# A change to a kernel

A Trainium2 kernel in Tile. Each change is traced through the code before it is run; then its result is given, and at the end why.

## The inputs

From the reference program:

~~~python
D_MODEL = 1024
BATCH = 1
SEQ = 512
DEPTH = 2
CHUNK = 64
Q_BLOCK = 128
PLE_DIM = 256
RMS_EPS = 1e-6
SB_HEADS = 8
SB_HEAD_DIM = 64
SB_WIDTH = SB_HEADS * SB_HEAD_DIM
DA_HEADS = 4
DA_HEAD_DIM = 64
DA_V_DIM = 2 * DA_HEAD_DIM
DA_QK_WIDTH = DA_HEADS * 2 * DA_HEAD_DIM
DA_WIDTH = DA_HEADS * DA_V_DIM
ROPE_THETA = 500000.0
ROPE_DIM = DA_HEAD_DIM // 4
N_GROUPS = 4
EXPERTS_PER_GROUP = 8
N_EXPERTS = N_GROUPS * EXPERTS_PER_GROUP
TOP_K = 2
EXPERT_HIDDEN = 256
MOE_BLOCK = 256
IN_SIZES = (SB_WIDTH, SB_WIDTH, SB_WIDTH, DA_QK_WIDTH, DA_QK_WIDTH, DA_WIDTH, D_MODEL, D_MODEL)
IN_WIDTH = sum(IN_SIZES)
IN_OFFSETS = tuple(int(o) for o in np.cumsum(IN_SIZES)[:-1])
DEPTH_2 = 1
HEAD_DIM = 64
SCALE = HEAD_DIM ** -0.5
NEG_INF = -1e30
EPS = 1e-6
A_GROUPS = ((128, 1), (512, 4), (2048, 16))
A_HEADS_PER_GROUP = 4
A_HEADS = A_HEADS_PER_GROUP * len(A_GROUPS)
A_WIDTH = A_HEADS * HEAD_DIM
A_OUT = A_HEADS_PER_GROUP * HEAD_DIM
LRU_WIDTH = D_MODEL // 2
LRU_C = 8.0
def setup_inputs(seed=0):
    out = dict(first_inputs(seed))
    for name, value in second_inputs(seed + 1).items():
        if name != "x":
            out[name + "_2"] = value
    return out
def setup_inputs(seed=0):
    import zlib
    import numpy as np
    out = dict(_drawn_inputs(seed))
    spreads = {}
    factors = {'b_router_group': 3.354,
     'g_ple': 14.838,
     'lru_ba_2': 42.466,
     'lru_bx_2': 8.0,
     'b_router_expert': 2.726}
    for name, (base, spread) in spreads.items():
        noise = np.random.default_rng([zlib.crc32(name.encode()), seed]).standard_normal(out[name].shape)
        drawn = base * np.exp(spread * noise) if base else spread * noise
        out[name] = jnp.asarray(drawn.astype(out[name].dtype))
    for name, factor in factors.items():
        out[name] = (out[name] * factor).astype(out[name].dtype)
    return out
~~~

## The kernel

This version passes the check below. Parts that the changes do not touch are left out, as marked.

~~~python
import math
from contextlib import ExitStack
import numpy as np
import concourse.bass as bass
import concourse.tile as tile
from concourse import mybir
from concourse.bass import ds
F32 = mybir.dt.float32
F32R = mybir.dt.float32r
BF16 = mybir.dt.bfloat16
I32 = mybir.dt.int32
AF = mybir.ActivationFunctionType
OP = mybir.AluOpType
AX = mybir.AxisListType
PSUM = bass.MemoryType.PSUM
S, D = 512, 1024
EPS = 1e-6
NEG = -1e30
MAGIC = 12582912.0
EARLY = dict(then=0, rope=-30, cut=20, norm=0, trans=0, route=0, fold=0, y=0, gather=0, hs=0, dma=0)
RAW, WHL, NWU = 4, 6, 6
LM, LH, LF = 1, 1, 3
ROPE_FREQ = (1.0, 0.1939227432012558, 0.03760603070259094, 0.007292664609849453, 0.0014142135623842478,
             0.00027424818836152554, 5.3182957344688475e-05, 1.0313385246263351e-05)
ROPE_SWAP = [(i + 8) % 16 if i < 16 else i for i in range(32)]
CONST = {}
def _const_array():
    cols = []
    pos = 0
    def put(name, a):
        nonlocal pos
        a = np.asarray(a, np.float32)
        cols.append(a)
        CONST[name] = (pos, a.shape[1])
        pos += a.shape[1]
# ... lines 36 to 42 left out
    put("iota", np.tile(np.arange(256), (128, 1)))
    put("slot", i[:, None] + 128 * np.arange(18)[None, :])
    put("down4", np.tile([4, 3, 2, 1], (128, 1)))
    put("down8", np.tile(np.arange(8, 0, -1), (128, 1)))
    put("d64", np.tile(1984 - 64 * np.arange(32), (128, 1)))
    put("e64", np.tile(64 * np.arange(32), (128, 1)))
# ... lines 49 to 59 left out
def _bucket(d):
    if d < 16:
        return max(d, 0)
    big = np.log(np.float32(d) / np.float32(16)) / np.float32(math.log(2048 / 16)) * np.float32(16)
    return min(16 + int(big), 31)
REL = {}
# ... lines 66 to 79 left out
CONST_ARRAY = _const_array()
REL_ARRAY = _rel_array()
class Kern:
    def __init__(self, ctx, tc, A, out, dbg=None, stop=None):
        self.tc, self.nc, self.A, self.out = tc, tc.nc, A, out
        self.dbg, self.stop = dbg or {}, stop
        self.n = 0
        self.const = ctx.enter_context(tc.tile_pool(name="const", bufs=1))
        self.sb = ctx.enter_context(tc.tile_pool(name="sb", bufs=1))
        self.ps = ctx.enter_context(tc.tile_pool(name="ps", bufs=1, space=PSUM))
        self.dr = ctx.enter_context(tc.tile_pool(name="dr", bufs=1, space=bass.MemoryType.DRAM))
        self.ph, self.padded = None, set()
        ctx.callback(lambda: self.ph.close())
        self.phase("mix")
    PHASES = {"mix": dict(tmp=9, g=4, f16=2, reset=1), "moe": dict(y=1, gs=2, g=5, X=2, hid=2, wu=NWU)}
    def phase(self, name):
        if self.ph is not None:
            self.ph.close()
        self.ph = ExitStack()
        self.n += 1
        self.phsb = self.ph.enter_context(self.tc.tile_pool(name=f"{name}{self.n}", bufs=1, reuse_waits="tile"))
        self.phbufs, self.phname = dict(self.PHASES[name]), name
        self.padded = {x for x in self.padded if not x[0]}
    def ring(self, tag, shape, dt, skip=0):
        if tag == "raw":
            return self.t(tag, shape, dt, bufs=RAW)
        o = skip // 4
        t = self.t(tag, [128, 1152], dt, bufs=WHL)[:, o:o + int(np.prod(shape[1:]))]
        return t if len(shape) == 2 else t.rearrange({3: "p (a b) -> p a b", 4: "p (a b c) -> p a b c"}[len(shape)],
                                                     **dict(zip("ab", shape[1:-1])))
    PADS = {("sb", "q"): 320, ("sb", "raw"): 192, ("mix", "tmp"): 64, ("mix", "f16"): 256, ("mix", "g"): 320, ("moe", "g"): 128}
    def t(self, tag, shape, dt=F32, bufs=None):
        self.n += 1
        pad = self.PADS.get((self.phname if tag in self.phbufs else "sb", tag), 0)
        if pad and (tag in self.phbufs, tag) not in self.padded:
            self.padded.add((tag in self.phbufs, tag))
            pool = self.phsb if tag in self.phbufs else self.sb
            self.nc.gpsimd.memset(pool.tile([128, pad // 4], F32, name=f"pad_{self.n}")[:, 0:1], 0.0)
        if tag in self.phbufs:
            return self.phsb.tile(shape, dt, tag=tag, name=f"{tag}_{self.n}", bufs=self.phbufs[tag])
        return self.sb.tile(shape, dt, tag=tag, name=f"{tag}_{self.n}", bufs=bufs)
    BUFS = {"q": 12, "o": 8}
    def F4(self, shape, dt=F32, tag="tmp"):
        return self.t(tag, shape, dt, bufs=self.BUFS.get(tag))
    def small(self, shape, dt=F32):
        return self.t("small", shape, dt, bufs=16)
    def pst(self, tag, shape, bufs):
        self.n += 1
        return self.ps.tile(shape, F32, tag=tag, name=f"{tag}_{self.n}", bufs=bufs)
    def mmps(self, shape):
        return self.pst("mm", shape, 2)
    def cst(self, shape, dt=F32, name=None):
        self.n += 1
        return self.const.tile(shape, dt, name=f"c_{name or ''}{self.n}")
    def consts(self):
        nc = self.nc
        keep = CONST["keep"][1]
        c = self.cst([128, keep], name="all")
        nc.sync.dma_start(c, self.A["const"][:, 0:keep])
        self.c = {k: c[:, a:a + w] for k, (a, w) in CONST.items() if a < keep}
        self.ident = self.c["ident"]
# ... lines 141 to 153 left out
        self.before = self.cst([128, 128], BF16, name="before")
        nc.vector.tensor_copy(self.before, c["before"])
        self.onesb = self.cst([128, 128], BF16, name="onesb")
        nc.vector.tensor_scalar(self.onesb, c["nones"], -1.0, None, op0=OP.mult)
    def rope_tables(self):
# ... lines 159 to 165 left out
        self.trig = self.dr.tile([128, 2, S], F32, name="trig")
# ... lines 167 to 172 left out
        for o, q, add in ((cs[:, 0], 0.0, 0.0), (cs[:, 1], 0.25, math.pi / 2)):
# ... lines 174 to 186 left out
    def copyH(self, o, i, eng, scale=1.0):
        nc = self.nc
        if eng == "act":
            nc.scalar.activation(o, i, AF.Copy, scale=scale)
        elif isinstance(scale, float) and scale == 1.0:
            nc.vector.tensor_copy(o, i)
        else:
            nc.vector.tensor_scalar(o, i, scale, None, op0=OP.mult)
    def subL(self, o, i, h, eng, scale=1.0):
        nc = self.nc
        h = h.bitcast(F32)
        e = nc.gpsimd if eng == "pool" else nc.vector
        if not (isinstance(scale, float) and scale == 1.0):
            self.nc.vector.scalar_tensor_tensor(o, i, scale, h, op0=OP.mult, op1=OP.subtract)
        else:
            e.tensor_sub(o, i, h)
    def wload(self, src, a, b, eH="act", eL="dve", skip=0):
        raw = self.ring("raw", [128, a, b], F32)
        for d, ap in src:
            self.nc.sync.dma_start(raw if d is None else raw[:, :, d], ap)
        return self.wcut(raw, a, b, eH, eL, skip)
    def early(self, what):
        return self.tc.high_priority(EARLY[what])
    def wcut(self, raw, a, b, eH="act", eL="dve", skip=0):
        h, l = (self.ring("wh", [128, a, b], F32R, skip) for _ in range(2))
        with self.early("cut"):
            self.copyH(h, raw, eH)
            self.subL(l, raw, h, eL)
        return h, l
    def wk(self, w, c0, kh):
        return [(None, w[:, c0:c0 + 256].rearrange("(p k) c -> p k c", k=8)[:, kh * 4:kh * 4 + 4])]
    def wn(self, w, c0, kh):
        return [(None, w[kh * 512:kh * 512 + 512, c0:c0 + 256].rearrange("(k p) c -> p k c", p=128))]
    def mm3(self, ps, aH, aL, bH, bL, first, last):
        mm = self.nc.tensor.matmul
        mm(ps, aH, bH, start=first, stop=False, skip_group_check=True)
        mm(ps, aH, bL, start=False, stop=False, skip_group_check=True)
        mm(ps, aL, bH, start=False, stop=last, skip_group_check=True)
    def mm3_heads(self, z, q, k, qs, n, last=True):
        for i, (x, y) in enumerate(((0, 0), (0, 1), (1, 0))):
            for m in range(2):
                r = slice(64 * m, 64 * m + 64)
                self.nc.tensor.matmul(z[:, m, :n], q[r, x, qs], k[r, y, :n], start=i == 0, stop=last and i == 2,
                                      skip_group_check=True)
    def load_x(self, src, between=()):
        xs = []
        for tt in range(4):
            x = self.F4([128, D], tag="q")
            self.nc.sync.dma_start(x, src[tt * 128:(tt + 1) * 128, :])
            xs.append(x)
            if tt < len(between):
                between[tt]()
        return xs
    def bcast(self, src, n):
        return bass.AP(tensor=src.tensor, offset=src.offset, ap=[[0, 128], [1, n]])
    def gbcast(self, g):
        t = self.F4([128, D])
        self.nc.sync.dma_start(t, self.bcast(g, D))
        return t
# ... lines 246 to 260 left out
    def squares(self, x, c, out):
        self.nc.scalar.activation(self.t("reset", [128, 256]), x[:, c * 256:c * 256 + 256], AF.Square,
                                  accum_out=out)
# ... lines 264 to 278 left out
    def scale_rows(self, h, x, r, gb):
        self.nc.vector.scalar_tensor_tensor(h.rearrange("t k p -> t p k"), x.rearrange("t (p k) -> t p k", k=8), r,
                                            gb.rearrange("t (p k) -> t p k", k=8), op0=OP.mult, op1=OP.mult)
    def stats(self, xs):
        ss = self.t("ss", [128, 4, 4], bufs=1)
        return ss, lambda c, tt: self.squares(xs[tt], c, ss[:, tt, c:c + 1])
    def two_norms(self, xs, g1, g2, dst):
# ... lines 286 to 289 left out
        hs = []
        def then(c, tt):
            cs = slice(c * 256, c * 256 + 256)
            nc.gpsimd.tensor_mul(ps[tt][:, cs], xs[tt][:, cs], b1[:, cs])
            self.squares(xs[tt], c, ss[:, tt, 0, c:c + 1])
            self.squares(ps[tt], c, ss[:, tt, 1, c:c + 1])
            if c == 3:
                s = self.small([128, 2])
                nc.vector.reduce_sum(s, ss[:, tt], axis=AX.X)
                nc.vector.scalar_tensor_tensor(s[:, 1:2], s[:, 0:1], EPS, s[:, 1:2], op0=OP.mult, op1=OP.add)
                h = self.F4([128, 8, 128])
                self.scale_rows(h, ps[tt], self.rstd(s[:, 1:2], D, eps=EPS * EPS), b2)
                hs.append(h)
                nc.scalar.activation(xs[tt], ps[tt], AF.Copy, scale=self.rstd(s[:, 0:1], D))
                nc.sync.dma_start(dst[tt * 128:tt * 128 + 128, :], xs[tt])
        return then, hs
    def transpose_h(self, h, tt, hT):
        nc = self.nc
        ps = self.pst("z", [128, 8, 128], 2)
        sl = slice(tt * 128, (tt + 1) * 128)
        with self.early("trans"):
            for i in range(8):
                nc.tensor.transpose(ps[:, i, :], h[:, i, :], self.ident)
            for half, o in enumerate(hT):
                p = ps[:, half * 4:half * 4 + 4]
                nc.scalar.activation(o[:, 0, :, sl], p, AF.Copy)
                nc.vector.tensor_sub(o[:, 1, :, sl], p, o[:, 0, :, sl].bitcast(F32))
    def new_hT(self):
        return [self.t("f16", [128, 2, 4, S], F32R) for _ in range(2)]
    def norm_T(self, xs, g, gb=None, then=None, ss=None, hs=None, lag=1):
        if hs is None:
            gb = self.gbcast(g) if gb is None else gb
# ... lines 322 to 324 left out
        for tt in range(4):
# ... lines 326 to 331 left out
        return hT
    def hk(self, hT, k, hl, sl=slice(None)):
        return hT[k // 4][:, hl, k % 4, sl]
    def proj_f(self, hT, w, c0, eL="dve"):
        ps = [self.mmps([128, S]) for _ in range(2)]
        for kh in range(2):
            wc = self.wload(self.wk(w, c0, kh), 4, 256, eL=eL)
            for mt in range(2):
                sl = slice(mt * 128, (mt + 1) * 128)
                for k in range(4):
                    self.mm3(ps[mt], wc[0][:, k, sl], wc[1][:, k, sl], hT[kh][:, 0, k], hT[kh][:, 1, k],
                             kh == 0 and k == 0, kh == 1 and k == 3)
        return ps
    def split_ps(self, o, ps, scale=1.0, eL="dve"):
        self.copyH(o[:, 0], ps, "act", scale)
        self.subL(o[:, 1], ps, o[:, 0], eL, scale)
    def tanh_half(self, o, i):
        self.last_tanh = self.nc.scalar.activation(o, i, AF.Tanh, scale=0.5)
    def after(self, ins, first):
        self.tc.add_manual_dep(ins.ins, first.ins.name, mybir.DependencyInfo(
            mybir.DependencyClass.NoSync, mybir.DependencyReason.DATA), reason="activation tables")
    def log_table(self, behind):
        self.pre = self.nc.scalar.preload_act_table_set("natural_log_exp_and_others")
        self.after(self.pre, behind)
    def dump(self, name, ap):
        if name in self.dbg:
            self.nc.sync.dma_start(self.dbg[name], ap)
    def dump_f(self, name, tiles):
        if name in self.dbg:
            for i, o in enumerate(tiles):
                t = self.F4([128, S])
                self.nc.vector.tensor_add(t, o[:, 0].bitcast(F32), o[:, 1].bitcast(F32))
                self.nc.sync.dma_start(self.dbg[name][i * 128:(i + 1) * 128], t)
    def proj_qk(self, hT, w, cols, scale, rope=False):
        nc = self.nc
        r = []
# ... lines 368 to 409 left out
    def all_of(self, f, *a):
        r = []
        for _ in f(*a, r):
            pass
        return r
    def sb_mask(self, e, n):
        e = e[:, :, n - 128:n]
        self.nc.gpsimd.affine_select(out=e, in_=e, pattern=[[0, 2], [-1, 128]],
                                     compare_op=OP.is_gt, fill=0.0, base=0, channel_multiplier=1)
    def weigh(self, po, v, vc, w):
        nk = w[0].shape[1]
        for x, y in ((0, 0), (1, 0), (0, 1)):
            for kt in range(nk):
                self.nc.tensor.matmul(po, v[kt // 2][:, x, kt % 2, vc], w[y][:, kt, :], start=x + y + kt == 0,
                                      stop=y == 1 and kt == nk - 1, skip_group_check=True)
# ... lines 425 to 506 left out
        for tt in range(4):
# ... lines 508 to 511 left out
        for tt in range(4):
# ... lines 513 to 516 left out
    def lam(self, l, lam_init):
# ... lines 518 to 530 left out
        return s[:, 0:1], g
    def add_out(self, xs, lhs, w, cfn, then=None):
        nc = self.nc
        for c in range(4):
# ... lines 535 to 545 left out
    def mix(self, l, x_src, xs, gb=None, ss=None):
# ... lines 547 to 572 left out
        def gate(c):
            g = [self.F4([128, 2, S], tag="g") for _ in range(2)]
            for i in range(2):
                for mt, ps in enumerate(self.proj_f(hT, w, 3072 + i * 1024 + c * 256)):
                    self.tanh_half(g[mt][:, i], ps)
            return g
# ... lines 579 to 609 left out
        xs = self.load_x(x_src)
        self.add_out(xs, mg, A["w_o"][l], self.wn, self.router(l, xs))
        return xs
    def router(self, l, xs):
# ... lines 614 to 628 left out
        hs = []
# ... lines 630 to 633 left out
        pz = None
        todo = []
        def turn(c, tt):
# ... lines 637 to 642 left out
            if tt == 3 or c == 3 and tt == 1:
                sl = slice(0, S) if c < 3 else slice(tt * 128 - 128, tt * 128 + 128)
                o = xT[c // 2][:, :, c % 2 * 2:c % 2 * 2 + 2, sl]
                nc.scalar.activation(o[:, 0], pz[:, :, sl], AF.Copy)
                nc.vector.tensor_sub(o[:, 1], pz[:, :, sl], o[:, 0].bitcast(F32))
                todo.append((3, lambda: logits(c, sl, o)))
        def logits(c, sl, o):
            for j in range(2):
                self.mm3(lt[:, sl], wrs[:, 0, 2 * c + j], wrs[:, 1, 2 * c + j], o[:, 0, j], o[:, 1, j],
                         c == 0 and j == 0, c == 3 and j == 1)
        def then(c, tt):
            nonlocal todo
            now = [f for n, f in todo if n == 1]
            todo = [(n - 1, f) for n, f in todo if n > 1]
            for f in now:
                f()
            todo.append((1, lambda: turn(c, tt)))
            if c == 3 and tt == 3:
                while todo:
                    todo.sort(key=lambda x: -x[0])
                    todo.pop()[1]()
            cs = slice(c * 256, c * 256 + 256)
            turned = lambda a: a.rearrange("t (p k) -> t p k", k=8)
            nc.gpsimd.tensor_mul(xg[tt][:, :, c * 32:c * 32 + 32].rearrange("t k p -> t p k"), turned(xs[tt][:, cs]),
                                 turned(gb[:, cs]))
            self.squares(xs[tt], c, ss[:, tt, c:c + 1])
            if c == 3:
                s = self.small([128, 1])
                nc.vector.reduce_sum(s, ss[:, tt], axis=AX.X)
                self.rstd(s, D, r[:, tt:tt + 1])
                hs.append([self.F4([128, 8, 128], F32R, "o") for _ in range(2)])
                if tt < 2:
                    self.copyH(hs[tt][0], xg[tt], "act", r[:, tt:tt + 1])
                    self.subL(hs[tt][1], xg[tt], hs[tt][0], "dve", r[:, tt:tt + 1])
        return then
    def moe_route(self, l, xs):
        A, nc = self.A, self.nc
        v = nc.vector
        lt, r, hs, xg = self.routed
        rel = self.rel_parts if l == 0 else None
        R = self.F4([128, 1024], tag="g")
        R2 = self.F4([128, 1024], tag="g")
        off = [0, 0]
        def cut(n, which=0):
            t = (R, R2)[which][:, off[which]:off[which] + n]
            off[which] += n
            assert off[which] <= 1024
            return t
# ... lines 691 to 695 left out
        for tt in (2, 3):
            self.after(nc.scalar.activation(hs[tt][0], xg[tt], AF.Copy, scale=r[:, tt:tt + 1]), first)
        ps = self.mmps([128, 4, 36])
        for tt in range(4):
# ... lines 700 to 711 left out
        def first_max(x, mx, n, wt, tmp, oh):
            v.tensor_tensor(tmp, x, b4(mx, n), op=OP.is_equal)
            v.tensor_mul(tmp, tmp, wt[:, None, :].to_broadcast([128, 4, n]))
            m2 = c4()
            v.reduce_max(m2, tmp, axis=AX.X)
            v.tensor_tensor(oh, tmp, b4(m2, n), op=OP.is_equal)
# ... lines 718 to 720 left out
        pr = cut(128).rearrange("p (t g e) -> p t g e", t=4, g=4)
# ... lines 722 to 730 left out
        E = cut(256, 1).rearrange("p (i t g e) -> p i t g e", i=2, t=4, g=4)
# ... lines 732 to 736 left out
        cp = self.mmps([128, 2, 4, 32])
        mm = nc.tensor.matmul
        mm(cp[:, 0], self.before, Eb, start=True, stop=False, skip_group_check=True)
        for tt in range(3):
            mm(cp[:, 0, tt + 1:], self.onesb, Eb[:, tt:tt + 1, :].to_broadcast([128, 3 - tt, 32]), start=False,
               stop=tt == 2, skip_group_check=True)
        for tt in range(4):
            mm(cp[:, 1, 0], self.onesb, Eb[:, tt], start=False, stop=tt == 3, skip_group_check=True)
        e64 = self.c["e64"]
        nb, oe, dl = cut(32, 1), self.t("oe", [128, 32], bufs=1), cut(32, 1)
        v.tensor_scalar(nb, cp[:, 1, 0], 1.0 / 64, -1.0 / 64 - 31.5 / 64, op0=OP.mult, op1=OP.add)
        v.tensor_scalar(nb, nb, MAGIC, MAGIC, op0=OP.add, op1=OP.subtract)
        v.tensor_scalar(nb, nb, 0.0, None, op0=OP.max)
        v.tensor_tensor_scan(oe, nb, nb, 0.0, op0=OP.add, op1=OP.bypass)
        it = self.t("ovt", [1, 32], I32, bufs=1)
        v.tensor_scalar(it[:, 16:17], oe[0:1, 31:32], -1.0, 0.0, op0=OP.add, op1=OP.max)
        v.tensor_sub(dl, oe, nb)
        v.scalar_tensor_tensor(dl, dl, 64.0, self.c["d64"], op0=OP.mult, op1=OP.add)
        V, W = (cut(128, 1).rearrange("p (t e) -> p t e", t=4) for _ in range(2))
        v.tensor_add(W, cp[:, 0], e64[:, None, :].to_broadcast([128, 4, 32]))
        v.scalar_tensor_tensor(V, cp[:, 0], 64.0, dl[:, None, :].to_broadcast([128, 4, 32]), op0=OP.is_ge, op1=OP.mult)
        v.tensor_add(V, V, W)
        v.tensor_mul(Ef, Ef, V[:, None].to_broadcast([128, 2, 4, 32]))
        G = self.t("gates", [128, 4, 4], bufs=1)
        v.reduce_sum(G[:, :, 2:4].rearrange("p t i -> p i t"), Ef, axis=AX.X)
        ge, gp, es = c16(), c4(), c4()
        v.tensor_sub(ge, gl, b4(gm, 4))
        nc.scalar.activation(ge, ge, AF.Exp)
        v.reduce_sum(gp, ge, axis=AX.X)
        v.reciprocal(gp, gp)
        v.tensor_sub(sel, sel, b4(m1, 8))
        v.tensor_sub(m2, m2, m1)
        nc.scalar.activation(sel, sel, AF.Exp)
        nc.scalar.activation(m2, m2, AF.Exp)
        v.reduce_sum(es, sel, axis=AX.X)
        v.reciprocal(es, es)
        v.tensor_mul(m2, m2, es)
        v.tensor_add(m1, m2, es)
# ... lines 775 to 779 left out
        GHL = self.t("ghl", [128, 4, 2, 3], F32R, bufs=1)
# ... lines 781 to 783 left out
        v.tensor_copy(d[:, :, 2], G[:, :, 2])
        v.tensor_copy(GHL[:, :, 0], d)
        last = v.tensor_sub(GHL[:, :, 1], d, GHL[:, :, 0].bitcast(F32))
        for tt in (2, 3):
            self.after(v.scalar_tensor_tensor(hs[tt][1], xg[tt], r[:, tt:tt + 1], hs[tt][0].bitcast(F32), op0=OP.mult,
                                              op1=OP.subtract), last)
        return hs, G, GHL, oe, it
    def moe(self, l, xs):
        A, nc = self.A, self.nc
        v = nc.vector
        mm = lambda *a, **k: nc.tensor.matmul(*a, **k, skip_group_check=True)
        wg, wu, wd = A["w_exp_gate"][l], A["w_exp_up"][l], A["w_exp_down"][l]
        pk = lambda w: w.rearrange("(p k) c -> p k c", k=8)
        NG = 17
        ne = lambda g: 1 if g == NG - 1 else 2
        if l == 0:
            self.rel_parts = self.rel_loads()
        IN, OUT = {}, {}
        for g, tags in ((0, ("raw", "raw", "wh", "wh")), (1, ("q",) * 4)):
            for c in range(4):
                for i in range(2):
                    t = self.F4([128, 2, 2, 256], tag="q") if tags[c] == "q" else self.ring(tags[c], [128, 2, 2, 256], F32)
                    for j, w in enumerate((wg, wu)):
                        nc.sync.dma_start(t[:, j], pk(w[2 * g + i])[:, 2 * c:2 * c + 2])
                    for k in range(2):
                        IN[g, i, 2 * c + k] = t[:, :, k]
        hs, G, GHL, oe, it = self.moe_route(l, xs)
        steps, up, dn = [], {}, {}
        for g in range(NG + 1):
            if g < NG:
                up[g] = len(steps)
                steps.append(("up", g))
            if g > 0:
                if g == NG:
                    steps.append(None)
                dn[g - 1] = len(steps)
                steps.append(("dn", g - 1))
        N = len(steps)
        extra = []
        def weights(g, i):
            if g < NG - 1:
                return wg[2 * g + i], wu[2 * g + i], wd[2 * g + i]
            if not extra:
                e = nc.values_load(it[0:1, 0:1], engines=[mybir.EngineType.SP], min_val=0, max_val=31,
                                   skip_runtime_bounds_check_because="one of the 32 experts")
                extra.extend(w[ds(e, 1)].rearrange("o a b -> (o a) b") for w in (wg, wu, wd))
            return extra
        way_in = [(g, h, i) for g in range(2, NG) for h in range(2) for i in range(ne(g))]
        way_out = [(g, k, i) for g in range(NG) for k in range(2) for i in range(ne(g))]
        out_tags = ("wh",) * 2 + ("raw",) * 4 + ("wh",) * 4
        loads, nout = {}, [0]
        def load_in():
            if way_in:
                g, h, i = way_in.pop(0)
                t = self.t("wu", [128, 2, 4, 256])
                for j, w in enumerate(weights(g, i)[:2]):
                    nc.sync.dma_start(t[:, j], pk(w)[:, 4 * h:4 * h + 4])
                for k in range(4):
                    IN[g, i, 4 * h + k] = t[:, :, k]
                loads.setdefault((up[g], 4 * h + 3), []).append(load_in)
        def load_out():
            if way_out:
                g, k, i = way_out.pop(0)
                tag = out_tags[nout[0] % 10]
                nout[0] += 1
                t = OUT[g, i, k] = self.ring(tag, [128, 1024], F32)
                nc.sync.dma_start(t, weights(g, i)[2][k * 128:k * 128 + 128])
                loads.setdefault((dn[g], 2 * k + 1), []).append(load_out)
        self.phase("moe")
        OHs, GSs, Xs, SG, Y, OHT, HID, PS = {}, {}, {}, {}, {}, {}, {}, {}
        todo = {}
        def at(s, *fs):
            todo.setdefault(max(s, 0), []).extend(fs)
        def gather_oh(u, tt):
            if tt == 0:
                pr = G[:, :, 2:4]
                if u > 0:
                    pr = self.small([128, 4, 2])
                    nc.vector.tensor_scalar(pr, G[:, :, 2:4], -256.0 * u, None, op0=OP.add)
                OHs[u] = self.F4([128, 4, 256], F32R, "g"), pr
            OH, pr = OHs[u]
            io = self.c["iota"]
            v.tensor_scalar(OH[:, tt], io, pr[:, tt, 0:1], None, op0=OP.is_equal)
            v.scalar_tensor_tensor(OH[:, tt], io, pr[:, tt, 1:2], OH[:, tt].bitcast(F32), op0=OP.is_equal, op1=OP.add)
        def gather_gates(u):
            OH = OHs[u][0]
            pg = self.pst("tp", [128, 2, 2, 3], 1)
            for p in range(2):
                for tt in range(4):
                    mm(pg[:, p], OH[:, tt, p * 128:p * 128 + 128], GHL[:, tt], start=p == 0 and tt == 0, stop=tt == 3)
            def gates():
                gs = self.small([128, 2, 4])
                v.tensor_copy(gs[:, :, 0:3], pg[:, :, 1])
                v.tensor_add(gs[:, :, 0:3], gs[:, :, 0:3], pg[:, :, 0])
                for p in range(2):
                    v.scalar_tensor_tensor(gs[:, p, 3:4], gs[:, p, 2:3], self.c["slot"][:, 2 * u + p:2 * u + p + 1],
                                           gs[:, p, 0:1], op0=OP.is_equal, op1=OP.mult)
                v.tensor_add(gs[:, :, 3], gs[:, :, 3], gs[:, :, 1])
                GSs[u] = gs[:, :, 3]
            return gates
        def gather_rows(u, kk):
            OH = OHs[u][0]
            if kk == 0:
                Xs[u] = self.t("X", [128, 8, 256])
            n = 128 * min(2, NG - 2 * u)
            pz = self.pst("z", [128, 2, 256], 2)
            for k in range(2):
                for hl in range(2):
                    for tt in range(4):
                        mm(pz[:, k, 0:n], hs[tt][hl][:, kk * 2 + k], OH[:, tt, 0:n],
                           start=k == 0 and hl == 0 and tt == 0, stop=hl == 1 and tt == 3)
            return lambda: nc.scalar.copy(Xs[u][:, kk * 2:kk * 2 + 2, 0:n], pz[:, :, 0:n])
        def back(u, p):
            n = 64 * ne(2 * u + p)
            if p == 0:
                oh = self.F4([128, 2, 512], F32R, "g")
                OHT[2 * u], OHT[2 * u + 1] = oh[:, 0], oh[:, 1]
            tp = self.pst("tp", [128, 4, 128], 1)
            for tt in range(4):
                nc.tensor.transpose(tp[0:n, tt], OHs[u][0][:, tt, p * 128:p * 128 + n].bitcast(F32), self.ident)
            return lambda: nc.scalar.copy(OHT[2 * u + p][0:n], tp[0:n].rearrange("p t s -> p (t s)"))
        def gate(g, part):
            u, p = divmod(g, 2)
            r = slice(0, 64 * ne(g))
            if part == 0:
                SG[g] = self.t("gs", [128, 256])
                self.tanh_half(SG[g][r], PS["a", g][r, 0])
            else:
                sg, pa = SG[g], PS["a", g]
                v.scalar_tensor_tensor(sg[r], sg[r], 1.0, pa[r, 0], op0=OP.add, op1=OP.mult)
                v.scalar_tensor_tensor(sg[r], sg[r], GSs[u][r, p:p + 1], pa[r, 1], op0=OP.mult, op1=OP.mult)
        def hidden(g):
            n = 64 * ne(g)
            th = self.pst("tp", [128, 2, n], 1)
            for k in range(2):
                nc.tensor.transpose(th[:, k], SG[g][0:n, k * 128:k * 128 + 128], self.ident[0:n, 0:n])
            hid = HID[g] = self.t("hid", [128, 2, n])
            return lambda: nc.scalar.copy(hid, th)
        def rows(g, x):
            n = 64 * ne(g)
            py = PS["y", g][0:n]
            if x == 0:
                Y[g] = self.F4([128, 1024], F32R, "q"), self.F4([128, 1024], F32R, "q")
                self.copyH(Y[g][0][0:n], py, "act")
            else:
                self.subL(Y[g][1][0:n], py, Y[g][0][0:n], "dve")
        def combine(gs, tt, h):
            po = self.pst("o", [128, 512], 1)
            cs = slice(h * 512, h * 512 + 512)
            for g in gs:
                n = 64 * ne(g)
                for x in range(2):
                    mm(po, OHT[g][0:n, tt * 128:tt * 128 + 128], Y[g][x][0:n, cs], start=g == gs[0] and x == 0,
                       stop=g == gs[-1] and x == 1)
            return lambda: v.tensor_add(xs[tt][:, cs], xs[tt][:, cs], po)
        def fold(ps):
            o = self.t("y", [64, ps.shape[1]])
            nc.scalar.copy(o, ps[64:128])
            return o, lambda: v.tensor_add(o, o, ps[0:64])
        def folded(key, g, ps, then):
            o, add = fold(ps)
            def rest():
                add()
                PS[key, g] = o if key == "y" else o.rearrange("p (j c) -> p j c", j=2)
                then()
            return rest
        def work(s):
# ... lines 951 to 969 left out
            else:
                py = PS["y", g] = self.pst("z", [128, 1024], 2)
                n = 2 * ne(g)
                for j in range(n):
                    for i in range(2):
                        k, q, e = (j // 2, j % 2, i) if two else (i, j, 0)
                        cs = slice(q * 512, q * 512 + 512)
                        mm(py[64 * i:64 * i + 64, cs], HID[g][:, k, 64 * e:64 * e + 64], OUT[g, e, k][:, cs],
                           start=k == 0 or not two, stop=k == 1 or not two)
                    for f in loads.pop((s, j), ()):
                        f()
                if two:
# ... lines 982 to 985 left out
        for u in range(1, 9):
            at(max(4 * u - 3, 1), lambda u=u: gather_gates(u))
        def back_rows(y):
            for j in range(7):
                for x in range(4):
                    at(min(4 * j + 6 + x, N), lambda j=j, x=x: combine((2 * j, 2 * j + 1), x, y))
        back_rows(0)
        for u in range(9):
            for x in range(4):
                if u:
                    at(max(4 * u - 4 + x, 1), lambda u=u, x=x: gather_rows(u, x))
                if x < 2 and 2 * u + x < NG:
                    at(max(4 * u - 2 + x, 1 + x), lambda u=u, x=x: back(u, x))
        back_rows(1)
        for u in range(1, 9):
            for tt in range(4):
                at(4 * u - 6 + tt // 2, lambda u=u, tt=tt: gather_oh(u, tt))
        self.moe_overflow(l, xs, hs, G, it, oe)
        for n in range(10):
            if n < 2:
                load_out()
            if n < NWU:
                load_in()
        for tt in range(4):
            gather_oh(0, tt)
        for kk in range(4):
            gather_rows(0, kk)()
        gather_gates(0)()
        self.moe_blocks(oe, it)
        for k in (3, 7):
            loads.setdefault((0, k), []).extend([load_out] * 4)
        ET = mybir.EngineType
        with self.tc.manual_schedule(engines={ET.PE, ET.Activation, ET.DVE, ET.Pool}):
            for s in range(N + 8):
                for f in todo.pop(s, ()):
                    f = f()
                    if callable(f):
                        f()
                if s < N and steps[s]:
                    work(s)
            assert not todo and not way_in and not way_out
        for t0 in (0, 2):
            po = [self.pst("z", [128, 2, 512], 2) for _ in range(2)]
            for g in range(14, NG):
                for tt in (t0, t0 + 1):
                    for h in range(2):
                        for x in range(2):
                            mm(po[tt - t0][:, h], OHT[g][0:64 * ne(g), tt * 128:tt * 128 + 128],
                               Y[g][x][0:64 * ne(g), h * 512:h * 512 + 512], start=g == 14 and x == 0, stop=g == NG - 1 and x == 1)
            for tt in (t0, t0 + 1):
                v.tensor_add(xs[tt], xs[tt], po[tt - t0].rearrange("p h c -> p (h c)"))
        self.phase("mix")
    def moe_blocks(self, oe, it):
        v = self.nc.vector
        ft = self.t("y", [1, 16, 32])
        v.tensor_tensor(ft, oe[0:1, None, :].to_broadcast([1, 16, 32]),
                        self.c["iota"][0:1, 0:16, None].to_broadcast([1, 16, 32]), op=OP.is_le)
        fe = self.small([1, 16])
        v.reduce_sum(fe, ft, axis=AX.X)
        v.tensor_scalar(it[:, 0:16], fe, 31.0, None, op0=OP.min)
    def moe_overflow(self, l, xs, hs, G, it, oe):
        A, nc = self.A, self.nc
        v = nc.vector
        mm = lambda *a, **k: nc.tensor.matmul(*a, **k, skip_group_check=True)
        ws = [A[n][l] for n in ("w_exp_gate", "w_exp_up", "w_exp_down")]
        base = self.t("ovb", [128, 1], bufs=1)
        v.memset(base, 2112.0)
        n = nc.values_load(it[0:1, 16:17], min_val=0, max_val=15,
                           skip_runtime_bounds_check_because="1024 rows make at most 16 blocks past the first")
        with self.tc.For_i(0, n) as i:
            self.moe_blocks(oe, it)
            e = nc.values_load(it[0:1, ds(i + 1, 1)], engines=[mybir.EngineType.SP], min_val=0, max_val=31,
                               skip_runtime_bounds_check_because="a block belongs to one of the 32 experts")
            wg, wu, wd = [w[ds(e, 1)].rearrange("o a b -> (o a) b") for w in ws]
            pr = self.small([128, 4, 2])
            v.tensor_scalar(pr, G[:, :, 2:4], base, None, op0=OP.subtract)
            OH = self.F4([128, 4, 64], F32R, "g")
            io = self.c["iota"][:, 0:64]
            for tt in range(4):
                v.tensor_scalar(OH[:, tt], io, pr[:, tt, 0:1], None, op0=OP.is_equal)
                v.scalar_tensor_tensor(OH[:, tt], io, pr[:, tt, 1:2], OH[:, tt].bitcast(F32), op0=OP.is_equal, op1=OP.add)
            pg = self.pst("o", [64, 4], 1)
            for tt in range(4):
                mm(pg, OH[:, tt].bitcast(F32), G[:, tt, 0:4], start=tt == 0, stop=tt == 3)
            gs = self.small([64, 4])
            v.tensor_scalar(gs[:, 0:1], pg[:, 2:3], base[0:64], None, op0=OP.subtract)
            v.tensor_tensor(gs[:, 0:1], gs[:, 0:1], self.c["slot"][0:64, 0:1], op=OP.is_equal)
            v.tensor_mul(gs[:, 1:2], pg[:, 0:1], gs[:, 0:1])
            v.tensor_scalar(gs[:, 0:1], gs[:, 0:1], 0.0, None, op0=OP.is_equal)
            v.tensor_mul(gs[:, 2:3], pg[:, 1:2], gs[:, 0:1])
            v.tensor_add(gs[:, 1:2], gs[:, 1:2], gs[:, 2:3])
            v.tensor_scalar(gs[:, 1:2], gs[:, 1:2], 0.5, None, op0=OP.mult)
            X = self.t("X", [128, 8, 64])
            pz = self.pst("z", [128, 8, 64], 2)
            for k in range(8):
                for hl in range(2):
                    for tt in range(4):
                        mm(pz[:, k], hs[tt][hl][:, k], OH[:, tt], start=k + hl + tt == 0, stop=hl == 1 and tt == 3)
            nc.scalar.copy(X, pz)
            pa = self.mmps([128, 2, 256])
            for h in range(2):
                w = self.t("wu", [128, 2, 4, 256])
                for j, a in enumerate((wg, wu)):
                    nc.sync.dma_start(w[:, j], a.rearrange("(p k) c -> p k c", k=8)[:, 4 * h:4 * h + 4])
                for k in range(4):
                    r = slice(k % 2 * 64, k % 2 * 64 + 64)
                    mm(pa[r], X[:, 4 * h + k], w[:, :, k], start=h == 0 and k < 2, stop=h == 1 and k > 1)
            gu = self.t("y", [64, 2, 256])
            nc.scalar.copy(gu, pa[64:128])
# ... lines 1095 to 1105 left out
            for k in range(2):
                w = self.t("wu", [128, 1024])
                nc.sync.dma_start(w, wd[k * 128:k * 128 + 128])
                for h in range(2):
                    cs = slice(h * 512, h * 512 + 512)
                    mm(py[64 * k:64 * k + 64, cs], hid[:, k], w[:, cs], start=True, stop=True)
            y = self.t("y", [64, 1024])
            nc.scalar.copy(y, py[64:128])
# ... lines 1114 to 1130 left out
    def ple_rows(self, l):
# ... lines 1132 to 1135 left out
        for tt in range(4):
# ... lines 1137 to 1144 left out
        for tt in range(4):
# ... lines 1146 to 1154 left out
        return pw
    def ple(self, l, xs, then=None):
        A, nc = self.A, self.nc
        hT = self.norm_T(xs, A["g_ple"][l])
# ... lines 1159 to 1174 left out
    def rel_loads(self):
        A, nc = self.A, self.nc
        rb = self.F4([128, 20])
        nc.vector.memset(rb[32:33], NEG)
        nc.sync.dma_start(rb[0:32], A["rel_bias_2"])
        oh = [self.F4([33, 1024]) for _ in range(2)]
        nr = REL_ARRAY.shape[1]
        nc.sync.dma_start(oh[0], A["rel"][:, 0:1024])
        nc.sync.dma_start(oh[1][:, 0:nr - 1024], A["rel"][:, 1024:nr])
        return rb, oh
    def rel_tables(self, rb, oh):
        nc = self.nc
        self.rel = {}
        for name, h0, nh in (("c", 12, 8), ("a0", 0, 4), ("a1", 4, 4), ("a2", 8, 4)):
# ... lines 1189 to 1198 left out
            d = self.dr.tile([nh, n + 1], F32, name=f"rel_{name}")
            nc.sync.dma_start(d[:, 0:n], b[:, 0:n])
            self.rel[name] = (d, n + 1)
    def rel_tile(self, name, h0, n, tag):
        d, pitch = self.rel[name]
        ap = d[:]
        w = self.ring("raw", [128, 2, n], F32) if tag == "raw" else self.F4([128, 2, n], tag=tag)
        self.nc.sync.dma_start(w, bass.AP(tensor=ap.tensor, offset=ap.offset + h0 * pitch,
                                          ap=[[1, 128], [pitch, 2], [1, n]]))
        return w
# ... lines 1209 to 1379 left out
    def lru(self, hT, w, between, after):
        A, nc = self.A, self.nc
        v = nc.vector
        pr = self.F4([32, 128])
# ... lines 1384 to 1388 left out
        P = self.t("lrup", [128, 8, 4], bufs=1)
# ... lines 1390 to 1485 left out
        return oB
    def hybrid(self, x_src, hs=None):
        A, nc = self.A, self.nc
        w = A["w_in_2"][0]
# ... lines 1490 to 1508 left out
        def gate(c, i):
            g = gates[c, i] = self.F4([128, 2, S], tag="g")
            for mt, ps in enumerate(self.proj_f(hT, w, 4864 + i * 1024 + c * 256, "pool")):
                self.tanh_half(g[:, mt], ps)
        oA = []
        def between(i):
            if i == 0:
                self.dilated_weights(lse)
            else:
                oA.extend(self.dilated_sum(lse, ogs))
# ... lines 1519 to 1543 left out
        xs = self.load_x(x_src)
        ss, then = self.stats(xs)
        self.add_out(xs, mg, A["w_out_2"][0], self.wn, then)
        return xs, ss
    def ffn(self, xs, ss, then):
        A, nc = self.A, self.nc
        wg, wd = A["w_gu_2"][0], A["w_down_2"][0]
# ... lines 1551 to 1565 left out
        def add(c, tt, acc):
            cs = slice(c * 256, c * 256 + 256)
            nc.vector.tensor_add(xs[tt][:, cs], xs[tt][:, cs], acc)
            then(c, tt)
# ... lines 1570 to 1590 left out
        for tt in range(4):
# ... lines 1592 to 1597 left out
    def last_norm(self, xs, g, dst):
# ... lines 1599 to 1601 left out
        ps = [self.F4([128, D], tag=tag) for tag in ("o", "o", "g", "g")]
        def then(c, tt):
            cs = slice(c * 256, c * 256 + 256)
            self.squares(xs[tt], c, ss[:, tt, c:c + 1])
            (nc.gpsimd if c < 3 else nc.vector).tensor_mul(ps[tt][:, cs], xs[tt][:, cs], gb[:, cs])
            if c == 3:
                s = self.small([128, 1])
                nc.vector.reduce_sum(s, ss[:, tt], axis=AX.X)
                r = self.rstd(s, D)
                nc.scalar.activation(ps[tt][:, 0:512], ps[tt][:, 0:512], AF.Copy, scale=r)
                nc.vector.tensor_scalar(ps[tt][:, 512:1024], ps[tt][:, 512:1024], r, None, op0=OP.mult)
                nc.sync.dma_start(dst[tt * 128:tt * 128 + 128, :], ps[tt])
        return then
def build(tc, A, out, dbg=None, stop=None):
    with ExitStack() as ctx:
        K = Kern(ctx, tc, A, out, dbg, stop)
        def dump(name, xs):
            for tt in range(4):
                K.dump(f"{name}_{tt}", xs[tt])
        def spill(name, xs):
            d = K.dr.tile([S, D], F32, name=name)
            for tt in range(4):
                K.nc.sync.dma_start(d[tt * 128:tt * 128 + 128, :], xs[tt])
            return d
        gb = []
        first = K.load_x(A["x"][0], (lambda: gb.append(K.gbcast(A["g_mix"][0])), K.consts))
        src, xs, ss = A["x"][0], first, None
        for l in range(2):
# ... lines 1630 to 1635 left out
            else:
                src = K.dr.tile([S, D], F32, name="x_2")
# ... lines 1638 to 1643 left out
        xs, ss = K.hybrid(src, hs)
        dump("y1", xs)
        K.ffn(xs, ss, K.last_norm(xs, A["g_final_2"], out))
_INS = ['x', 'p', 'positions', 'g_mix', 'w_in', 'lam_q1', 'lam_k1', 'lam_q2', 'lam_k2', 'g_subln', 'w_br_a',
# ... lines 1648 to 1651 left out
def kernel(**inputs):
# ... lines 1653 to 1658 left out
    aps = {n: nc.dram_tensor(n, a.shape, mybir.dt.from_np(a.dtype), kind="ExternalInput").ap()
           for n, a in arrays.items()}
    A = {n: aps[f"in_{n}_dram"] for n in _INS}
    A["const"], A["rel"] = aps["const_dram"], aps["rel_dram"]
    out = nc.dram_tensor("out_0_dram", (1, S, D), F32, kind="ExternalOutput").ap()
# ... lines 1664 to 1668 left out
~~~

## The check

Each version is built for the chip and then run in the instruction-level simulator with its race detector on. The run must end, and the outputs must be finite and agree with the reference within bounds. A version can fail by a data race, a semaphore race, a deadlock, NaN or inf, wrong values, a read of memory that it has not written, or a refusal by the build. The simulator fills memory that was never written with NaN and refuses most reads of bytes that still belong to an earlier tile. Tile gives a tile its slot at its first write; tiles of one tag take their slots in the order in which the code first writes them, while other ready work may be reordered; a deadlock over slots is found when the kernel is built.

## Change 1, to the kernel above

~~~diff
--- before.py
+++ after.py
@@ -675,7 +675,7 @@
                     self.copyH(hs[tt][0], xg[tt], "act", r[:, tt:tt + 1])
                     self.subL(hs[tt][1], xg[tt], hs[tt][0], "dve", r[:, tt:tt + 1])
         return then
-    def moe_route(self, l, xs):
+    def moe_route(self, l, xs, then):
         A, nc = self.A, self.nc
         v = nc.vector
         lt, r, hs, xg = self.routed
@@ -759,6 +759,8 @@
         v.tensor_mul(Ef, Ef, V[:, None].to_broadcast([128, 2, 4, 32]))
         G = self.t("gates", [128, 4, 4], bufs=1)
         v.reduce_sum(G[:, :, 2:4].rearrange("p t i -> p i t"), Ef, axis=AX.X)
+        self.positions = G
+        then()
         ge, gp, es = c16(), c4(), c4()
         v.tensor_sub(ge, gl, b4(gm, 4))
         nc.scalar.activation(ge, ge, AF.Exp)
@@ -807,7 +809,19 @@
                         nc.sync.dma_start(t[:, j], pk(w[2 * g + i])[:, 2 * c:2 * c + 2])
                     for k in range(2):
                         IN[g, i, 2 * c + k] = t[:, :, k]
-        hs, G, GHL, oe, it = self.moe_route(l, xs)
+        OHs = {}
+        def gather_oh(u, tt):
+            if tt == 0:
+                pr = self.positions[:, :, 2:4]
+                if u > 0:
+                    pr = self.small([128, 4, 2])
+                    nc.vector.tensor_scalar(pr, self.positions[:, :, 2:4], -256.0 * u, None, op0=OP.add)
+                OHs[u] = (self.F4([128, 4, 256], F32R, "q" if u == 0 else "g")), pr
+            OH, pr = OHs[u]
+            io = self.c["iota"]
+            v.tensor_scalar(OH[:, tt], io, pr[:, tt, 0:1], None, op0=OP.is_equal)
+            v.scalar_tensor_tensor(OH[:, tt], io, pr[:, tt, 1:2], OH[:, tt].bitcast(F32), op0=OP.is_equal, op1=OP.add)
+        hs, G, GHL, oe, it = self.moe_route(l, xs, lambda: [gather_oh(0, tt) for tt in range(4)])
         steps, up, dn = [], {}, {}
         for g in range(NG + 1):
             if g < NG:
@@ -850,21 +864,10 @@
                 nc.sync.dma_start(t, weights(g, i)[2][k * 128:k * 128 + 128])
                 loads.setdefault((dn[g], 2 * k + 1), []).append(load_out)
         self.phase("moe")
-        OHs, GSs, Xs, SG, Y, OHT, HID, PS = {}, {}, {}, {}, {}, {}, {}, {}
+        GSs, Xs, SG, Y, OHT, HID, PS = {}, {}, {}, {}, {}, {}, {}
         todo = {}
         def at(s, *fs):
             todo.setdefault(max(s, 0), []).extend(fs)
-        def gather_oh(u, tt):
-            if tt == 0:
-                pr = G[:, :, 2:4]
-                if u > 0:
-                    pr = self.small([128, 4, 2])
-                    nc.vector.tensor_scalar(pr, G[:, :, 2:4], -256.0 * u, None, op0=OP.add)
-                OHs[u] = self.F4([128, 4, 256], F32R, "g"), pr
-            OH, pr = OHs[u]
-            io = self.c["iota"]
-            v.tensor_scalar(OH[:, tt], io, pr[:, tt, 0:1], None, op0=OP.is_equal)
-            v.scalar_tensor_tensor(OH[:, tt], io, pr[:, tt, 1:2], OH[:, tt].bitcast(F32), op0=OP.is_equal, op1=OP.add)
         def gather_gates(u):
             OH = OHs[u][0]
             pg = self.pst("tp", [128, 2, 2, 3], 1)
@@ -888,10 +891,11 @@
             n = 128 * min(2, NG - 2 * u)
             pz = self.pst("z", [128, 2, 256], 2)
             for k in range(2):
-                for hl in range(2):
-                    for tt in range(4):
-                        mm(pz[:, k, 0:n], hs[tt][hl][:, kk * 2 + k], OH[:, tt, 0:n],
-                           start=k == 0 and hl == 0 and tt == 0, stop=hl == 1 and tt == 3)
+                for tt in range(4):
+                    mm(pz[:, k, 0:n], hs[tt][0][:, kk * 2 + k], OH[:, tt, 0:n], start=k == 0 and tt == 0, stop=False)
+            for k in range(2):
+                for tt in range(4):
+                    mm(pz[:, k, 0:n], hs[tt][1][:, kk * 2 + k], OH[:, tt, 0:n], start=False, stop=tt == 3)
             return lambda: nc.scalar.copy(Xs[u][:, kk * 2:kk * 2 + 2, 0:n], pz[:, :, 0:n])
         def back(u, p):
             n = 64 * ne(2 * u + p)
@@ -1000,17 +1004,15 @@
         for u in range(1, 9):
             for tt in range(4):
                 at(4 * u - 6 + tt // 2, lambda u=u, tt=tt: gather_oh(u, tt))
+        for kk in range(4):
+            gather_rows(0, kk)()
+        gather_gates(0)()
         self.moe_overflow(l, xs, hs, G, it, oe)
         for n in range(10):
             if n < 2:
                 load_out()
             if n < NWU:
                 load_in()
-        for tt in range(4):
-            gather_oh(0, tt)
-        for kk in range(4):
-            gather_rows(0, kk)()
-        gather_gates(0)()
         self.moe_blocks(oe, it)
         for k in (3, 7):
             loads.setdefault((0, k), []).extend([load_out] * 4)
~~~

### Trace

1. Hunks in order.
 - `moe_route` takes a `then` argument. After the `reduce_sum` into `G[:, :, 2:4]` it sets `self.positions = G` and calls `then()`.
 - `gather_oh` and `OHs` move above the `moe_route` call. `G` becomes `self.positions`, and the tag for u = 0 becomes "q" (pool `sb`, 12 slots) instead of "g" (pool of the "moe" phase, 5 slots).
 - The old `gather_oh` and the `OHs` entry of the dict line are removed.
 - `gather_rows` runs hl = 0 for both k, then hl = 1 for both k, in one "z" tile.
 - `gather_rows(0, kk)()` and `gather_gates(0)()` move in front of `moe_overflow`. The four calls of `gather_oh(0, tt)` there go away. Tags touched: "X", "small", PSUM "z" and "tp".

2. Names. `gather_oh` uses `self.positions`, `self.F4`, `self.small`, `self.c`, `nc`, `v` and `OHs`; `nc` and `v` are bound at the top of `moe`, and `OHs = {}` precedes the definition. `moe_route` binds `self.positions` on the line before `then()`. Later lambdas for u = 1..8 run in the same call of `moe`, before the next layer rebinds it. `gather_gates`, `gather_rows` and `back` read `OHs[u][0]` from the enclosing scope, which still exists. The only printed caller of `moe_route` passes the lambda.

3. Are the positions final when `then()` runs? `v.reduce_sum(G[:, :, 2:4]..., Ef)` writes all eight columns for the two choices and four token tiles, and `Ef` was multiplied by `V` two lines earlier. The later printed code only reads them: `v.tensor_copy(d[:, :, 2], G[:, :, 2])`. Lines 775 to 779 and 781 to 783 are left out, so a write there cannot be excluded from print. The printed lines put the complete value in place, and `V` already contains the `dl` and `W` terms. Columns 0 and 1 of `G` are possibly not yet written, but `gather_oh` reads only 2:4. `gather_gates` and the overflow loop, which need the gates, still come after `moe_route` returns.

4. OH for u = 0. Shape [128, 4, 256] at 4 bytes is 4096 bytes a partition, exactly a "q" tile such as `x = self.F4([128, D], tag="q")`; no slot grows. "q" is not a key of `PHASES["mix"]` or `PHASES["moe"]`, so `self.t` takes it from `self.sb`, which is not closed by `self.phase("moe")`. With "g" the tile would have come from the mix pool, closed before its readers; the `"q" if u == 0 else "g"` line closes that. The operands are DVE work on SBUF: `io` and two [P, 1] fp32 scalars, the same instructions as before. The second reads `OH[:, tt]` in place with matching indices.

5. Can "q" run out of slots? Live on arrival: xs 4, the g = 1 weights in `("q",) * 4`, total 8; OH makes 9 of 12. The tag held by `xg` is in a left-out part of `router`. Even if it were "q", `xg[0]` and `xg[1]` are last read in `router` by `subL`, so slots come free without waiting for anything behind OH. The weight tiles are first written by DMA, which does not depend on `moe_route`.

6. The release of OH 0. Its readers are `gather_rows(0, ..)`, `gather_gates(0)`, and `back(0, 0)`, `back(0, 1)` at steps max(-2, 1) = 1 and max(-1, 2) = 2. Steps are up0, up1, dn0, up2, dn1, so `PS["y", 0]` is first made at step 2 and `Y[0]` comes after it. The todo of step 2 is issued before `work(2)`. So `Y[0]` needs 2 of 3 free slots. `Y[1]` comes after dn1 at step 4, by which time OH and the g = 1 weights (read in up1, step 1) have been released: 4 + 2 + 2 = 8. A middle trip, j = 3: the combines are at 18 to 21, unchanged, and hold no extra "q" tile. The last trips, `Y[14]` to `Y[16]`, have 6 + 4 xs plus whatever precedes, as in the original. Manual order therefore does not put a waiter ahead of its release.

7. The overflow loop now runs while OH 0, `Xs[0]` and `GSs[0]` are live. "X" has 2 slots: `Xs[0]` holds one, and the loop's `X = self.t("X", [128, 8, 64])` takes the other and is dead at the end of each trip. `Xs[1]` first appears from `gather_rows(1, 0)` at step 1, after the loop. "small" has 16: `GSs[0]` holds one; the printed loop adds `fe`, `pr`, `gs`. Does the loop use "q"? Its left-out lines might take it for output halves; three slots remain. The printed lines use "g", "X", "wu", "y", "hid" only through unseen parts or directly. Nothing printed exceeds the supply. "g" is relieved: one fewer tile there.

8. PSUM across the loop. `gather_rows(0, kk)()` calls the evacuation at once, so every "z" tile is released by the `nc.scalar.copy`. `gather_gates(0)()` evacuates "tp" by `v.tensor_copy` and `v.tensor_add`. Nothing in PSUM stays live into `For_i`. The vector add reads one PSUM tensor, `pg[:, :, 0]`, and one SBUF tensor, which is legal.

9. The accumulation reorder. `pz` is [128, 2, 256] fp32, 2048 bytes, one bank. Trip k = 0, tt = 0 starts and clears the bits of the bank over all four quadrants, as the Trainium skill's PSUM page describes. tt = 1..3 add. For k = 1, tt = 0 has `start=False` on columns 256 to 511, whose bits are clear, so it overwrites; tt = 1..3 add. The second loops, with hl = 1, have `start=False` everywhere and find bits set in both halves, so they add. Would a second start clear the first half's partial sums? There is none: `start=k == 0 and tt == 0` is true once. For u = 8, n = 128: columns 0..127 and 256..383, same logic. `mm` carries `skip_group_check=True`. The sum per element keeps the order hl = 0 tt 0..3, then hl = 1 tt 0..3, so values do not move.

10. Inputs of the moved rows. `hs[tt][1]` for tt = 2, 3 is written at the end of `moe_route` behind `last`; `gather_rows(0)` follows the return in code, so Tile records the dependency. `GHL` too is written by then, its second half by `last` itself. Are the NoSync edges on DVE circular? They point from `last` to later instructions; the instructions of `gather_oh` depend only on `G` and the constants, so no cycle arises.

11. Loop registers: `it[:, 16:17]` is written in `moe_route`; the final `self.moe_blocks(oe, it)` still follows the loop. Loads and `NWU` order are untouched.

12. Weighing. No fault is established. The riskiest new access is the read of OH 0 in "q" across the overflow loop and the phase change; it is closed by the allocation from `self.sb` with 12 slots and by `back(0, 1)` at step 2. Remaining doubt lies in left-out lines of the loop and `moe_route`. The forecast is a pass.

Verdict before the run: it passes the check (chance of passing: 83 in 100).

### Result

The version deadlocked.

~~~text
DeadlockException: Deadlock detected!
Tile ovb_1909_11866 (needed by I-11867, InstMemset from kernel.py::1054) is waiting for a slot of tag 'ovb' of pool 'sb' (bufs=1); all of that tag's slots are held by ovb_701_4414.
Tile raw_746_4668 (needed by I-4669, InstDMACopy from kernel.py::864) is waiting for a slot of tag 'raw' of pool 'sb' (bufs=4); all of that tag's slots are held by raw_656_4149, raw_657_4152, raw_658_4155, raw_659_4158.
Tile q_691_4288 (needed by I-4289, InstTensorScalarPtr from kernel.py::822) is waiting for a slot of tag 'q' of pool 'sb' (bufs=12); all of that tag's slots are held by q_555_3464, q_556_3466, q_557_3468, q_558_3470, q_664_4173, q_665_4176, q_666_4179, q_667_4182, q_668_4185, q_669_4188, q_670_4191, q_671_4194.
Tile wh_750_4684 (needed by I-4685, InstDMACopy from kernel.py::864) is waiting for a slot of tag 'wh' of pool 'sb' (bufs=6); all of that tag's slots are held by wh_660_4161, wh_661_4164, wh_662_4167, wh_663_4170, wh_733_4619, wh_735_4624.
Tile o_1166_7012 (needed by I-7013, InstDMACopy from kernel.py::1136) is waiting for a slot of tag 'o' of pool 'sb' (bufs=8); all of that tag's slots are held by o_629_3976, o_630_3977, o_637_4024, o_638_4025, o_644_4073, o_645_4074, o_651_4140, o_652_4141.
If the tiles on a line above must be live at the same time, raise bufs= for their tag or give some of them another tag.
  line 1666, in kernel: with tile.TileContext(nc) as tc:
~~~

## Trying a fix

The first slot request to fail in the code's order is `q_691`, the OH of u = 0: all 12 "q" slots are held by `q_555` to `q_558`, the four xs, and `q_664` to `q_671`. Step 5 counts four g = 1 weights, but `("q",) * 4` names a tag per `c` and the inner loop over `i` makes two tiles each: eight. 4 + 8 + 1 = 13. Those eight are read by up1, behind the rows that need OH, so none is released first. The change's `"q" if u == 0 else "g"` set this off; the other lines wait behind it. OH 0 needs a slot of the persistent pool, free now. "wh" has six: four hold g = 0 weights, and the two others, `wh_733` and `wh_735`, are outgoing weights first written later. A 13th "q" slot would cost 4096 bytes a partition.

~~~diff
--- before.py
+++ after.py
@@ -817,5 +817,5 @@
                     pr = self.small([128, 4, 2])
                     nc.vector.tensor_scalar(pr, self.positions[:, :, 2:4], -256.0 * u, None, op0=OP.add)
-                OHs[u] = (self.F4([128, 4, 256], F32R, "q" if u == 0 else "g")), pr
+                OHs[u] = (self.ring("wh", [128, 4, 256], F32R) if u == 0 else self.F4([128, 4, 256], F32R, "g")), pr
             OH, pr = OHs[u]
             io = self.c["iota"]
~~~

OH 0 takes the fifth "wh" slot, the first `load_out` the sixth. The second waits for g = 0 weights, released by up0 before dn0 reads it at step 2. The tenth `load_out` waits for OH, released by `back(0, 1)` at step 2; its reader is dn2, step 6. Neither wait is circular. The 4096-byte view fits the 4608-byte slot, so space stays equal. A left-out "wh" use in the overflow loop remains a small risk; a pass is likely. Chance of passing: 84 in 100.

The patched version passed the check.

The run confirms that "wh" has room for OH 0 and that neither later `load_out` wait is circular; the patched version was not run on a chip. "Those eight are read by up1" rests on left-out lines of `work`: likely, not printed. The patch cures the fault and keeps the early one-hot. The second `load_out` now waits for a slot, and the tenth waits for OH 0 in place of a g = 0 weight tile. A 13th "q" slot would be another place for OH 0, if SBUF has room for it; that was not run.

## Why change 1 failed

By the rule in the section on the check, a tile gets its slot at its first write; if every holder's last use lies behind that write, no order of the instructions exists. Before the change OH 0 took a "g" slot in the pool of the "moe" phase, which has five, so it never competed with xs and the prefetched weights.

On a chip. The build stops while the instructions are being ordered, so no program exists and nothing reaches a chip.

On a chip. The build stops while the instructions are being ordered, so no program exists and nothing reaches a chip.

The trace in hindsight. Step 5 went wrong at "total 8; OH makes 9 of 12": it read the length of the tag tuple as the number of tiles. The tags of g = 0 could have shown the slip: two "raw" entries fill four "raw" slots.

Step 6 carried the error on: "`Y[0]` needs 2 of 3 free slots" takes its 3 from the false count, and it looked for OH's release without asking whether OH could be placed. Step 7's "three slots remain" is also false, and step 12 then called the "q" placement closed by "12 slots".

With the right count, the question is who frees a "q" slot before OH exists. The xs are still added to in `combine`, and the g = 1 weights are likely read in up1, behind the rows of u = 0.

Step 9 holds: its accumulation order also stands in the patched version.

To carry over. When a tile moves to another tag, count one tile per executed allocation across all nested loops, for as long as that tile is live, not one per entry of a tag list. If the slots are full, check that some holder can be released without the moved tile.
